# A change to a kernel

A Trainium2 kernel in raw Bass. Each change is traced through the code before it is run; then its result is given, and at the end why.

## The inputs

From the reference program:

~~~python
D_MODEL = 1024
BATCH = 1
SEQ = 512
DEPTH = 1
MEM_LEN = 256
EPS = 1e-6
SSD_HEADS = 16
SSD_HEAD_DIM = 64
SSD_WIDTH = SSD_HEADS * SSD_HEAD_DIM
SSD_GROUPS = 4
SSD_STATE = 128
CONV_WIDTH = 4
SSD_CHUNK = 128
CONV_CH = SSD_WIDTH + 2 * SSD_GROUPS * SSD_STATE
DA_HEADS = 8
DA_HEAD_DIM = 64
DA_V_DIM = 2 * DA_HEAD_DIM
DA_WIDTH = DA_HEADS * DA_V_DIM
Q_BLOCK = 128
NUM_BUCKETS = 32
MAX_DISTANCE = 128
IN_SIZES = (SSD_WIDTH, CONV_CH, SSD_HEADS, DA_WIDTH, DA_WIDTH, DA_WIDTH)
IN_WIDTH = SSD_WIDTH + CONV_CH + SSD_HEADS + 3 * DA_WIDTH
MIX_WIDTH = SSD_WIDTH + DA_WIDTH
CROSS_HEADS = 4
CROSS_HEAD_DIM = D_MODEL // CROSS_HEADS
D_FF = 2816
N_ATTN_HEADS = 8
HEAD_DIM = 64
ATTN_WIDTH = N_ATTN_HEADS * HEAD_DIM
CONV_GROUPS = 8
CONV_WIDTH_2 = 512
CONV_K = 3
D_FF_2 = 4 * D_MODEL
PLE_DIM = 256
SPLIT_SIZES = (ATTN_WIDTH, ATTN_WIDTH, ATTN_WIDTH, CONV_WIDTH_2, CONV_WIDTH_2, CONV_WIDTH_2, D_MODEL, D_MODEL)
D_IN = sum(SPLIT_SIZES)
_drawn_inputs = setup_inputs
def setup_inputs(seed=0):
    out = dict(first_inputs(seed))
    for name, value in second_inputs(seed + 1).items():
        if name != "x":
            out[name + "_2"] = value
    return out
def setup_inputs(seed=0):
    import zlib
    import numpy as np
    out = dict(_drawn_inputs(seed))
    spreads = {}
    factors = {'norm_ffn1_w': 3.701,
     'conv_b': 5.553,
     'd_skip': 5.176,
     'ssd_norm_w': 3.892,
     'subln_w': 4.89,
     'norm_cross_w': 8.0,
     'norm_mem_w': 8.0,
     'norm_ffn2_w': 6.735,
     'g_ple_2': 23.659}
    for name, (base, spread) in spreads.items():
        noise = np.random.default_rng([zlib.crc32(name.encode()), seed]).standard_normal(out[name].shape)
        drawn = base * np.exp(spread * noise) if base else spread * noise
        out[name] = __import__('jax').numpy.asarray(drawn.astype(out[name].dtype))
    for name, factor in factors.items():
        out[name] = (out[name] * factor).astype(out[name].dtype)
    return out
~~~

## The kernel

This version passes the check below. Parts that the changes do not touch are left out, as marked.

~~~python
from contextlib import ExitStack
import numpy as np
import concourse.bass as bass
from concourse import mybir
F32 = mybir.dt.float32
F32R = mybir.dt.float32r
ALU = mybir.AluOpType
ACT = mybir.ActivationFunctionType
AX_X = mybir.AxisListType.X
ds = bass.ds
P = 128
S = 512
TT = S // P
D = 1024
DC = D // P
FF = 2816
FC = FF // P
ML = 256
# ... lines 19 to 28 left out
AH, AV = 8, 128
# ... lines 30 to 35 left out
STAGES = [
    ("ffn1_in", 2 * FC), ("ffn1_out", 24),
    ("xbc", 16), ("z", 8), ("q", 8), ("k", 8), ("v", 8), ("mix_ssd", 8), ("mix_attn", 8),
# ... lines 39 to 43 left out
TILES = {"ffn1_in": 2 * FC, "ffn1_out": 8, "xbc": 16, "q": 8, "k": 8, "mix_ssd": 8, "mix_attn": 8,
# ... lines 45 to 47 left out
UNIT0, TILE0 = {}, {}
_u = _t = 0
for _name, _n in STAGES:
    UNIT0[_name], TILE0[_name] = _u, _t
    _u += _n
    _t += TILES.get(_name, 0)
UNITS = _u
assert UNITS % RING == 0 and all(v % 2 == 0 for v in TILE0.values())
OPERANDS = ["load", "ffn1_out", "mix_attn", "co", "ffn2_out", "branch2", "post", "pmlp"]
SUMS = ["load", "ffn1_out", "mix_attn", "co", "ffn2_out", "o2", "post", "down", "pmlp"]
# ... lines 58 to 70 left out
def build(nc, wstream, xT, memT, pT, cols_d, rows_d, wdt_d, relb_d, consts_d, onehot_d, pen_d, out):
    ctx = ExitStack()
    with ctx:
        sems = {}
        def sem(name):
            if name not in sems:
                sems[name] = ctx.enter_context(nc.semaphore(name))
            return sems[name]
        def norm_sem(step):
            return sem(f"norm_{step}")
        def norm_count(step, name, k):
            n = NORMS.index(name)
            more = {"root": 2, "row": 1}.get(step, 0)
# ... lines 84 to 129 left out
        assert cursor[0] <= REGION_END
        def at(name, kb, shape, dt=F32):
            off = REGION + int(kb * 1024)
            size = int(np.prod(shape)) * 4
            assert off + size <= REGION_END, (name, off + size - REGION_END)
# ... lines 135 to 191 left out
        def in_gx(name, kb, shape):
            assert kb * 1024 + int(np.prod(shape)) * 4 <= 2 * DC * S * 4
# ... lines 194 to 215 left out
        m_T = at("m_T", 16, [DC, ML])
# ... lines 217 to 250 left out
        y_o2 = at("y_o2", 0, [DC, S])
        pn_t = at("pn_t", 38, [S])
        post_sq = at("post_sq", 56, [DC, S])
        up_hi = at("up_hi", 16, [HC, S], F32R)
        up_lo = at("up_lo", 48, [HC, S], F32R)
        f_acc = at("f_acc", 80, [DC, S])
        up_t = at("up_t", 0, [S])
        up_a = at("up_a", 2, [S])
        p_T = at("p_T", 4, [2, S])
        p_hi = at("p_hi", 8, [2, S], F32R)
        p_lo = at("p_lo", 12, [2, S], F32R)
        proj = at("proj", 16, [DC, S])
        ple_t = at("ple_t", 32, [S])
        ple_g = at("ple_g", 34, [S])
        ple_o = at("ple_o", 36, [DC, S])
        bank = [ctx.enter_context(nc.psum_tensor(f"bank{i}", [P, S], F32)) for i in range(8)]
        bias_r = nc.dram_tensor("bias_rows", (AH, BIAS_W + 1), F32, kind="Internal").ap()
        bias_t = nc.dram_tensor("bias_spread", (AH, P, BIAS_W + 1), F32, kind="Internal").ap()
        unit_raw = [sem(f"unit_raw{i}") for i in range(RING)]
        unit_hi = sem("unit_hi")
        unit_lo = sem("unit_lo")
        unit_done = sem("unit_done")
        tile_free = sem("tile_free")
        def wait(eng, s, value):
            if not isinstance(value, int) or value > 0:
                eng.wait_ge(s, value)
        def blocks(eng, n, body, peel=0):
            for i in range(peel):
                body(i)
            if n - peel == 1:
                body(n - 1)
            elif n > peel:
                with eng.Fori(peel, n) as i:
                    body(i)
        SIDE = 28
        KP = KH // 2
        def side_tiles(p, slot):
            n = 2 + 6 * p + 2 * slot
            return tuple(i for i in (n, n + 1) if i < SIDE)
        SIDE_BANK = [1, 0] + [0, 1, 0, 1, 0, 1] + [0, 1, 1, 0, 1, 0] * 3 + [0, 1]
# ... lines 291 to 296 stand in the diff
            for s in range(RING):
                sp.dma_start(w_raw[:, s, :], wstream[s]).then_inc(unit_raw[s], 16)
            with sp.Fori(1, UNITS // RING) as r:
                for s in range(RING):
                    sp.wait_ge(unit_lo, r * RING + (s - RING + 1))
                    sp.dma_start(w_raw[:, s, :], wstream[ds(r * RING + s, 1)].rearrange("a p n -> (a p) n"))\
                      .then_inc(unit_raw[s], 16)
            for m in range(DC):
                sp.wait_ge(sem("out_ready"), m + 1)
                sp.dma_start(out[m * P:(m + 1) * P, :], ple_o[:, m, :]).then_inc(sem("out_stored"), 16)
            sp.wait_ge(sem("out_stored"), 16 * DC)
        @block.gpsimd
        def _(pool):
            def split_unit(r, s):
                pool.wait_ge(unit_hi, r * RING + (s + 1))
                for q in range(4):
                    part = slice(q * UNIT // 4, (q + 1) * UNIT // 4)
                    ins = nc.gpsimd.tensor_tensor(w_lo[:, s, part], w_raw[:, s, part], w_hi[:, s, part].bitcast(F32),
                                                  ALU.subtract)
                ins.then_inc(unit_lo, 1)
            def rounds(a, b):
                with pool.Fori(a, b) as r:
                    for s in range(RING):
                        split_unit(r, s)
            def post_sums(name):
                for m in range(DC):
                    pool.wait_ge(sem("squared"), square_count(name, m + 1))
                    pool.wait_ge(sem("summed"), sum_count(name, m + 1))
                    nc.gpsimd.tensor_tensor(sumsq[:, :], sumsq[:, :], post_sq[:, m, :], ALU.add)\
                      .then_inc(sem("summed"), 1)
            done = 0
            for stage, name in (("up_a", "post"), ("ple2", "pmlp")):
                r = UNIT0[stage] // RING
                rounds(done, r)
                for s in range(RING - 1):
                    split_unit(r, s)
                post_sums(name)
                split_unit(r, RING - 1)
                done = r + 1
            rounds(done, UNITS // RING)
        @block.tensor
        def _(pe):
            def products(slot, blk, dst, rhs, first, last):
                hi = w_hi[:, slot, blk * P:(blk + 1) * P]
                lo = w_lo[:, slot, blk * P:(blk + 1) * P]
# ... lines 342 to 344 left out
            def tiles(stage, rhs, chunks, body, peel=0, ready=None, n=S, hooks=(), banks=2, together=1):
                per = -(-chunks // UC)
                assert (body * per) % RING == 0
                at_block = dict(hooks)
                def block_of(i):
                    start = 0
                    if first(i) and together > 1:
                        start = together
                        pe.wait_ge(tile_free, TILE0[stage])
                        for k in range(chunks):
                            ready(k)
                            for j in range(together):
                                if k == 0:
                                    pe.wait_ge(unit_lo, UNIT0[stage] + j + 1)
                                mm = products((UNIT0[stage] + j) % RING, k, bank[j][:, 0:n], rhs(k), k == 0,
                                              k == chunks - 1)
                                if k == chunks - 1:
                                    mm.then_inc(unit_done, 1)
                        if (together - 1, chunks - 1) in at_block:
                            at_block[(together - 1, chunks - 1)]()
                    for j in range(start, body):
# ... lines 366 to 368 left out
                        for uu in range(per):
                            jj = j * per + uu
                            pe.wait_ge(unit_lo, UNIT0[stage] + i * (body * per) + (jj + 1))
                            kk = range(uu * UC, min(chunks, (uu + 1) * UC))
                            for k in kk:
                                if ready and (first(i) and j == 0):
                                    ready(k)
                                mm = products((UNIT0[stage] + jj) % RING, k - uu * UC, dst, rhs(k),
# ... lines 377 to 379 left out
                            mm.then_inc(unit_done, 1)
                blocks(pe, TILES[stage] // body, block_of, peel)
            def token_group(stage, g, lhs, n_tiles, group, order_of=(2, 3, 4, 5), between=None):
                for u in range(4):
                    U = UNIT0[stage] + 4 * g + u
# ... lines 385 to 398 left out
                    mm.then_inc(unit_done, 1)
# ... lines 400 to 499 left out
            def q_half(n):
                c, half = n // 2, n % 2
                if half == 0:
                    pe.wait_ge(unit_lo, UNIT0["q"] + c + 1)
                    pe.wait_ge(tile_free, TILE0["q"] + c)
                for k in range(4 * half, 4 * half + 4):
                    mm = products((UNIT0["q"] + c) % RING, k, bank[0][:, :], gx(k), k == 0, k == DC - 1)
                if half == 1:
                    mm.then_inc(unit_done, 1)
# ... lines 509 to 531 left out
            pe.wait_ge(tile_free, TILE0["mix_ssd"])
            def ssd_half(h, half):
                if half == 0:
                    pe.wait_ge(unit_lo, UNIT0["mix_ssd"] + h + 1)
                    pe.wait_ge(tile_free, TILE0["mix_ssd"] + h)
                for k in range(4 * half, 4 * half + 4):
                    mm = products((UNIT0["mix_ssd"] + h) % RING, k, bank[1][:, :], (ys_hi[:, k, :], ys_lo[:, k, :]),
                                  k == 0, k == DC - 1)
                if half == 1:
                    mm.then_inc(unit_done, 1)
            def score(h, i, c):
                n = h * 8 + i * 2 + c
                wait(pe, sem("score_read"), n - 2)
                hp = slice(c * 64, c * 64 + 64)
                nc.tensor.matmul(bank[2 + n % 3][:, 0:(i + 1) * P], q_T[hp, h, i * P:(i + 1) * P],
                                 k_T[hp, h, 0:(i + 1) * P], start=True, stop=True).then_inc(sem("score"), 1)
            def turn(h):
                pe.wait_ge(sem("diffed"), h + 1)
                if h > 0:
                    pe.wait_ge(sem("wT_dve"), 2 * h)
                    pe.wait_ge(sem("wT_act"), h)
                for j in range(TT):
                    for i in range(j, TT):
                        base = 2 * P * (j == 3)
                        mm = nc.tensor.transpose(
                            bank[5 + min(j, 2)][:, base + (i - j) * P:base + (i - j + 1) * P],
                            prob[:, h % 2, 0, P * (i * (i + 1) // 2 + j):P * (i * (i + 1) // 2 + j + 1)], ident)
                mm.then_inc(sem("turned"), 1)
            def values(h):
                pe.wait_ge(sem("wT_dve"), 2 * (h + 1))
                pe.wait_ge(sem("wT_act"), h + 1)
                wait(pe, sem("o_copied"), h)
                off = 0
                for j in range(TT):
                    w = S - j * P
                    mm = nc.tensor.matmul(bank[0][:, j * P:S], v_tok[:, j, h * AV:(h + 1) * AV],
                                          w_T[:, off:off + w], start=(j == 0), stop=(j == TT - 1),
                                          skip_group_check=True)
                    off += w
                mm.then_inc(sem("o_mm"), 1)
            def head_stat(h):
                pe.wait_ge(sem("o_squared"), h + 1)
                for t in range(TT):
                    mm = nc.tensor.matmul(bank[7][:, 384 + h * TT + t:385 + h * TT + t], o_sq[:, t * P:(t + 1) * P],
                                          ones[:, 0:1], start=True, stop=True)
                mm.then_inc(sem("o_stat"), 1)
            for h in range(AH + 2):
# ... lines 579 to 600 stand in the diff
                for t in range(TT):
                    mm = nc.tensor.matmul(bank[4 + h % 4][:, t * P:(t + 1) * P],
                                          o_rstd[:, h * TT + t:h * TT + t + 1].to_broadcast([P, P]), ident,
                                          start=True, stop=True)
                mm.then_inc(sem("o_row"), 1)
            def head_ready(k):
                pe.wait_ge(sem("o_lo"), k + 1)
                if k + 4 < AH:
                    factor_row(k + 4)
            for h in range(4):
                factor_row(h)
            tiles("mix_attn", lambda k: (o_hi[:, k, :], o_lo[:, k, :]), DC, 4, peel=1, banks=4, together=3,
                  ready=head_ready)
            def m_stat():
                pe.wait_ge(sem("m_sum"), DC + 1)
                for t in range(MT):
                    mm = nc.tensor.matmul(bank[6][:, t:t + 1], m_sum[:, t * P:(t + 1) * P], ones[:, 0:1],
                                          start=True, stop=True)
                mm.then_inc(sem("m_stat"), 1)
            def m_rows():
                pe.wait_ge(sem("m_col"), 1)
                for t in range(MT):
                    mm = nc.tensor.matmul(bank[6][:, t * P:(t + 1) * P], m_rstd[:, t:t + 1].to_broadcast([P, P]),
                                          ident, start=True, stop=True)
                mm.then_inc(sem("m_rowed"), 1)
            tiles("ck", lambda k: (m_hi[:, k, :], m_lo[:, k, :]), DC, 4, peel=1, n=ML,
                  ready=lambda k: pe.wait_ge(sem("m_lo"), k + 1),
                  hooks=(((0, 7), m_stat), ((1, 7), m_rows)))
            for g in range(2):
                token_group("cv", g, (m_hi, m_lo), MT, 16 + 2 * g)
            tiles("cq", gx, DC, 4, peel=1, ready=gx_ready("mix_attn"), hooks=norm_hooks("n_cross", "mix_attn"))
            pe.wait_ge(tile_free, TILE0["co"])
            pe.wait_ge(sem("token_free"), 20)
            def x_score(n):
                hd, i = n // TT, n % TT
                wait(pe, sem("x_exp"), n - 2)
                for e in range(2):
                    mm = nc.tensor.matmul(bank[2 + n % 3][:, 0:ML], qx_T[:, 2 * hd + e, i * P:(i + 1) * P],
                                          kx_T[:, 2 * hd + e, :], start=(e == 0), stop=(e == 1))
                mm.then_inc(sem("x_score"), 1)
# ... lines 641 to 670 left out
            def side(n):
                pe.wait_ge(unit_lo, UNIT0["conv2"] + n + 1)
# ... lines 673 to 675 left out
                for k in range(DC):
                    mm = products((UNIT0["conv2"] + n) % RING, k, bank[SIDE_BANK[n]][:, :], gx(k), k == 0,
                                  k == DC - 1)
                mm.then_inc(unit_done, 1)
# ... lines 680 to 741 left out
            with pe.Fori(0, 2) as i:
                for j in range(4):
                    pe.wait_ge(unit_lo, UNIT0["branch2"] + i * 4 + (j + 1))
# ... lines 745 to 749 left out
                    mm.then_inc(unit_done, 1)
# ... lines 751 to 769 left out
            def project(j):
                pe.wait_ge(unit_lo, UNIT0["proj2"] + j + 1)
# ... lines 772 to 776 left out
                mm.then_inc(unit_done, 1)
# ... lines 778 to 787 left out
        def _(act):
# ... lines 789 to 793 left out
            def round_unit(v, j):
# ... lines 795 to 801 left out
                wait(act, unit_done, v - RING + 1)
                nc.scalar.copy(w_hi[:, j, :], w_raw[:, j, :]).then_inc(unit_hi, 1)
            def ahead(stage, i, per_block, j):
                u = UNIT0[stage] + j + RING - 1
                if isinstance(i, int):
                    round_unit(u + i * per_block, u % RING)
                else:
                    round_unit((i * per_block + u, i * (per_block // RING * 16) + 16 * (u // RING + 1)), u % RING)
# ... lines 810 to 823 left out
            def residual_stage(stage, weight, per, body=4, peel=0, beside=None):
                def block_of(i):
                    for j in range(body):
                        for uu in range(per):
                            ahead(stage, i, body * per, j * per + uu)
# ... lines 829 to 833 left out
            def just_round(stage, per_block=4):
                def block_of(i):
                    for j in range(per_block):
                        ahead(stage, i, per_block, j)
                blocks(act, dict(STAGES)[stage] // per_block, block_of)
            def token_evac(stage, g, dst, scale, n_tiles, func, factor, between=None):
                act.wait_ge(*factor)
                for u in range(4):
                    ahead(stage, 0, 4, 4 * g + u)
                    if between:
                        between(4 * g + u)
                act.wait_ge(unit_done, UNIT0[stage] + 4 * g + 4)
# ... lines 846 to 848 left out
            def ffn(name, norm_name, weight, out_peel=0):
                def block_of(i):
                    for j in range(2):
                        c = i * 2 + j
                        if not (first(i) and j == 1):
                            ahead(f"{name}_in", i, 4, 2 * j)
                        if first(i) and j == 0:
                            norm(norm_name)
                            for uu in (1, 2):
                                ahead(f"{name}_in", i, 4, uu)
                        act.wait_ge(tile_free, TILE0[f"{name}_in"] + c * 2 + 1)
                        nc.scalar.activation(ff_silu[:, :], ff_gate[:, :], ACT.Silu).then_inc(sem("ffn_silu"), 1)
                        if not (first(i) and j == 0):
                            ahead(f"{name}_in", i, 4, 2 * j + 1)
# ... lines 863 to 866 left out
            def final_residual():
                def block_of(i):
                    for j in range(4):
                        for uu in range(3):
                            ahead("ffn2_out", i, 12, 3 * j + uu)
# ... lines 872 to 911 left out
            def xbc(x_part):
                def block_of(i):
                    for j in range(4):
                        c = i * 4 + j
                        ahead("xbc", i, 4, j)
# ... lines 917 to 938 left out
            for n in range(TT * SG + 2):
                if n < TT * SG:
                    t, g, b = n // SG, n % SG, n % 2
                    if n % 2 == 1:
                        ahead("q", 0, 4, n // 2)
# ... lines 944 to 950 left out
                    nc.scalar.activation(decay[:, b, :, :], seg[:, b, :, :], ACT.Exp, scale=-1.0)\
                      .then_inc(sem("decayed"), 1)
                if n > 1:
                    t, g = (n - 2) // SG, (n - 2) % SG
                    act.wait_ge(sem("cell_done"), n - 1)
                    wait(act, sem("y_squared"), n - 2)
                    nc.scalar.activation(ysq_tmp[:, :], z_tok[:, t, g * 256:(g + 1) * 256], ACT.Square,
                                         accum_out=y_sq[:, n - 2:n - 1]).then_inc(sem("y_squared"), 1)
            act.wait_ge(sem("y_squared"), TT * SG)
            nc.scalar.activation(y_root[:, :], y_sq[:, :], ACT.Sqrt, bias=eps_col[:, :], scale=1.0 / 256)\
              .then_inc(sem("y_rooted"), 1)
            def load_bias(h):
                act.dma_start(bias_h[h % 2][:, :], bass.AP(bias_t.tensor, h * P * (BIAS_W + 1) + P - 1, [[BIAS_W, P], [1, S]]))\
                   .then_inc(sem(f"bias_in{h % 2}"), 16)
            act.wait_ge(sem("summed"), sum_count("ffn1_out", DC + 1))
            act.wait_ge(sem("bias_spread"), 16)
            load_bias(0)
            load_bias(1)
            just_round("k")
            v_factor = (norm_sem("col"), norm_count("col", "n_mix", 1))
            def round_y(j):
                act.wait_ge(sem("ys_turned"), j + 1)
                nc.scalar.activation(ys_hi[:, j, :], bank[6 + j % 2][:, :], ACT.Copy,
                                     scale=col("ssd_norm_w", j)).then_inc(sem("ys_hi"), 1)
            for g in range(2):
                token_evac("v", g, v_tok, rstd_col, TT, ACT.Copy, v_factor, between=round_y)
            act.wait_ge(sem("lam_dots"), 2)
            nc.scalar.activation(lam[:, 2:4], lam[:, 0:2], ACT.Exp).then_inc(sem("lam_exp"), 1)
            def exps(h, n0, n1):
                for n in range(n0, n1):
                    i, c = n // 2, n % 2
                    act.wait_ge(sem("score_read"), h * 8 + n + 1)
                    seg = prob[:, h % 2, c, P * (i * (i + 1) // 2):P * ((i + 1) * (i + 2) // 2)]
                    nc.scalar.activation(seg, seg, ACT.Exp, bias=amin[:, h % 2, c * 4 + i:c * 4 + i + 1], scale=-1.0,
                                         accum_out=rsum[:, h % 2, c * 4 + i:c * 4 + i + 1])\
                      .then_inc(sem("exped"), 1)
            for h in range(AH + 1):
                if h < AH:
                    exps(h, 0, 3)
                if h > 0:
# ... lines 991 to 998 stand in the diff
                if h > 0:
# ... lines 1000 to 1010 stand in the diff
            def memory_tile(m):
                if m == 0:
                    act.wait_ge(sem("m_in"), 16)
                act.wait_ge(sem("m_sum"), m + 1)
                nc.scalar.activation(m_sq[:, :], m_T[:, m, :], ACT.Square).then_inc(sem("m_square"), 1)
                nc.scalar.activation(m_hi[:, m, :], m_T[:, m, :], ACT.Copy, scale=col("norm_mem_w", m))\
                  .then_inc(sem("m_hi"), 1)
            residual_stage("mix_attn", "norm_cross_w", 1, body=8, peel=1, beside=memory_tile)
            act.wait_ge(sem("m_stat"), 1)
            nc.scalar.activation(m_root[:, :], bank[6][:, 0:MT], ACT.Sqrt, bias=eps_col[:, :], scale=1.0 / D)\
              .then_inc(sem("m_root"), 1)
            just_round("ck")
            act.wait_ge(sem("m_col"), 1)
            for g in range(2):
                token_evac("cv", g, vx, m_rstd, MT, ACT.Copy, (sem("m_col"), 1))
            for j in range(8):
                ahead("cq", 0, 4, j)
                if j == 0:
                    norm("n_cross")
            for n in range(XH * TT + 4):
                if n < XH * TT:
                    act.wait_ge(sem("x_min"), n + 1)
                    wait(act, sem("x_turned"), n - 3)
                    nc.scalar.activation(px[:, n % 4, :], bank[2 + n % 3][:, 0:ML], ACT.Exp,
                                         bias=xmin[:, n:n + 1], scale=-1.0, accum_out=xsum[:, n:n + 1])\
                      .then_inc(sem("x_exp"), 1)
                if n > 3 and (n - 4) % TT == TT - 1:
                    for e in range(2):
                        c = 2 * ((n - 4) // TT) + e
                        act.wait_ge(sem("ox_mm"), c + 1)
                        nc.scalar.copy(ox_hi[:, c, :], bank[7 - 6 * e][:, :]).then_inc(sem("ox_hi"), 1)
            residual_stage("co", "norm_ffn2_w", 1)
            ffn("ffn2", "n_ffn2", None)
            ahead("qk2", 0, 4, 0)
            norm("n_fin", 2)
            act.wait_ge(sem("n_fin_var"), 1)
            nc.scalar.activation(fin[:, 16:20], fin[:, 0:4], ACT.Sqrt, bias=eps_col[:, :])\
              .then_inc(norm_sem("root"), 1)
            nc.scalar.activation(fin[:, 20:24], fin[:, 8:12], ACT.Sqrt).then_inc(norm_sem("root"), 1)
            for j in range(1, 8):
                ahead("qk2", 0, 4, j)
            token_evac("v2", 0, v2_tok, rstd_col, TT, ACT.Copy, (norm_sem("col"), norm_count("col", "n_fin", 1)))
            def side(n):
                ahead("conv2", 0, SIDE, n)
# ... lines 1055 to 1100 left out
            with act.Fori(0, 2) as i:
                for j in range(4):
                    ahead("branch2", i, 4, j)
# ... lines 1104 to 1106 left out
            def o2_block(i):
                for j in range(4):
                    ahead("o2", i, 4, j)
# ... lines 1110 to 1123 left out
            def up_stage(stage, half):
                def block_of(i):
                    for j in range(4):
                        c = i * 4 + j
                        if not (first(i) and half == 0 and j in (1, 2)):
                            ahead(stage, i, 4, j)
                        if first(i) and j == 0 and half == 0:
                            norm("n_mlp")
                            for uu in (1, 2):
                                ahead(stage, i, 4, uu)
# ... lines 1134 to 1143 left out
            def down_block(i):
                for j in range(4):
                    m = i * 4 + j
                    ahead("down_b", i, 8, 2 * j)
                    ahead("down_b", i, 8, 2 * j + 1)
# ... lines 1149 to 1153 left out
            for j in range(3):
                ahead("proj2", 0, 4, j)
            norm("n_pmlp")
            ahead("proj2", 0, 4, 3)
            post("pmlp", "g_ple_2")
            for m in range(DC):
                if m not in (1, 2):
                    ahead("ple2", 0, 4, m)
                if m == 0:
                    norm("n_ple")
                    ahead("ple2", 0, 4, 1)
                    ahead("ple2", 0, 4, 2)
# ... lines 1166 to 1168 left out
        def _(dve):
# ... lines 1170 to 1186 left out
            def add_square(stage, m):
                dve.wait_ge(sem("squared"), square_count(stage, m + 1))
                dve.wait_ge(sem("summed"), sum_count(stage, m + 1))
                nc.vector.tensor_tensor(sumsq[:, :], sumsq[:, :], square[:, :], ALU.add).then_inc(sem("summed"), 1)
            def add_square2(m):
                dve.wait_ge(sem("squared2"), m + 1)
                dve.wait_ge(sem("summed2"), m + 1)
                nc.vector.tensor_tensor(sumsq2[:, :], sumsq2[:, :], square2[:, :], ALU.add)\
# ... lines 1195 to 1200 left out
            def residual_stage(stage, weight, per, alpha, norm_name, body=4, peel=0, beside=None, banks=2):
                start_sums()
                def block_of(i):
                    for j in range(body):
                        m = i * body + j
                        dve.wait_ge(unit_done, UNIT0[stage] + m * per + per)
                        nc.vector.scalar_tensor_tensor(out=tile_of(x, m), in0=bank[j % banks][:, :], scalar=alpha,
                                                       in1=tile_of(x, m), op0=ALU.mult, op1=ALU.add)\
# ... lines 1209 to 1214 left out
            def scaled_tiles(stage, dst, count, scale=None, body=4, row=None, first=0):
                def block_of(i):
                    for j in range(body):
                        c = i * body + j
                        dve.wait_ge(unit_done, UNIT0[stage] + first + c + 1)
# ... lines 1220 to 1228 left out
            def ffn(name, norm_name, weight):
                def block_of(i):
                    for j in range(2):
                        c = i * 2 + j
                        T, U = TILE0[f"{name}_in"] + 2 * c, UNIT0[f"{name}_in"] + 2 * c
                        if first(i) and j == 0:
                            norm(norm_name)
                        dve.wait_ge(unit_done, U + 1)
                        nc.vector.tensor_tensor(ff_gate[:, :], bank[2 * j][:, :], rstd_row[:, :], ALU.mult)\
                          .then_inc(tile_free, 1)
                        dve.wait_ge(unit_done, U + 2)
# ... lines 1240 to 1255 left out
                def out_block(i):
                    for j in range(4):
                        m = i * 4 + j
                        xm = tile_of(x, m)
                        dve.wait_ge(unit_done, UNIT0["ffn2_out"] + m * 3 + 3)
                        nc.vector.scalar_tensor_tensor(out=xm, in0=bank[j % 2][:, :], scalar=0.5, in1=xm,
                                                       op0=ALU.mult, op1=ALU.add).then_inc(tile_free, 1)
# ... lines 1263 to 1294 left out
            def conv_block(i):
                for j in range(4):
# ... lines 1297 to 1299 left out
                    dve.wait_ge(unit_done, UNIT0["xbc"] + c + 1)
# ... lines 1301 to 1305 left out
                    nc.vector.tensor_scalar(conv_acc[:, :], conv_in[:, 0:S], col_at("conv_w", c),
                                            col_at("conv_b", c), ALU.mult, ALU.add).then_inc(sem("xbc_conv"), 1)
                    for k in range(1, 4):
                        dve.wait_ge(sem("xbc_conv"), c * 4 + k)
                        nc.vector.scalar_tensor_tensor(out=conv_acc[:, :], in0=conv_in[:, k:k + S],
                                                       scalar=col_at("conv_w", c + 16 * k), in1=conv_acc[:, :],
                                                       op0=ALU.mult, op1=ALU.add).then_inc(sem("xbc_conv"), 1)
# ... lines 1313 to 1318 left out
            for t in range(TT):
                ins = nc.vector.scalar_tensor_tensor(out=dt_pre[:, t, :], in0=bank[6][:, t * SH:(t + 1) * SH],
                                                     scalar=rstd_col[:, t:t + 1], in1=bias,
                                                     op0=ALU.mult, op1=ALU.add)
# ... lines 1323 to 1365 left out
            def ssd_back(n):
# ... lines 1367 to 1375 left out
                nc.vector.tensor_tensor(y_b[:, :, :], r4(bank[4 + b][:, 0:256]), y_a[:, :, :], ALU.add)\
                  .then_inc(sem("y_step"), 1)
                if t > 0:
# ... lines 1379 to 1381 left out
                    nc.vector.tensor_tensor(y_b[:, :, :], y_b[:, :, :], y_c[:, :, :], ALU.add)\
# ... lines 1383 to 1385 left out
                    nc.vector.tensor_tensor(state[:, g, :, :], r4(bank[6 + b][:, 0:256]), state[:, g, :, :],
                                            ALU.add)
# ... lines 1388 to 1393 left out
            for n in range(TT * SG + 1):
                if n < TT * SG:
                    ssd_front(n)
                if n % 2 == 1:
                    c = n // 2
                    dve.wait_ge(unit_done, UNIT0["q"] + c + 1)
                    nc.vector.scalar_tensor_tensor(out=q_T[:, c, :], in0=bank[0][:, :], scalar=-0.125,
                                                   in1=rstd_row[:, :], op0=ALU.mult, op1=ALU.mult)\
                      .then_inc(tile_free, 1)
                if n > 0:
                    ssd_back(n - 1)
            dve.wait_ge(sem("y_rooted"), 1)
            link(nc.vector.reciprocal(y_rstd[:, :], y_root[:, :]))
            def scale_y(n):
                t, g = n // SG, n % SG
                z = z_tok[:, t, g * 256:(g + 1) * 256]
                nc.vector.tensor_scalar(z, z, y_rstd[:, n:n + 1], None, ALU.mult).then_inc(sem("y_norm"), 1)
            for c in range(8):
                dve.wait_ge(unit_done, UNIT0["k"] + c + 1)
                nc.vector.tensor_tensor(k_T[:, c, :], bank[c % 2][:, :], rstd_row[:, :], ALU.mult).then_inc(tile_free, 1)
                scale_y(2 * c)
                scale_y(2 * c + 1)
            for j in range(DC):
                dve.wait_ge(sem("ys_hi"), j + 1)
                nc.vector.scalar_tensor_tensor(out=ys_lo[:, j, :], in0=bank[6 + j % 2][:, :],
                                               scalar=col("ssd_norm_w", j), in1=ys_hi[:, j, :].bitcast(F32),
                                               op0=ALU.mult, op1=ALU.subtract).then_inc(sem("ys_lo"), 1)
            dve.wait_ge(unit_done, UNIT0["mix_ssd"])
            r = lambda n: rows[:, ROWS[n]:ROWS[n] + SHD]
            for n, (a, b) in enumerate((("lambda_q1", "lambda_k1"), ("lambda_q2", "lambda_k2"))):
                nc.vector.tensor_tensor_reduce(lam_tmp[:, :], r(a), r(b), 1.0, 0.0, ALU.mult, ALU.add,
                                               lam[:, n:n + 1]).then_inc(sem("lam_dots"), 1)
                dve.wait_ge(sem("lam_dots"), n + 1)
            link(nc.vector.tensor_scalar(subln[:, :], col("subln_w", 0), 1.0 - LAMBDA_INIT, None, ALU.mult))
            dve.wait_ge(sem("lam_exp"), 1)
            link(nc.vector.tensor_tensor(lam[:, 4:5], lam[:, 3:4], lam[:, 2:3], ALU.subtract))
            link(nc.vector.tensor_scalar(lam[:, 5:6], lam[:, 4:5], -LAMBDA_INIT, None, ALU.add))
            def combine(h):
                b = h % 2
                dve.wait_ge(sem("exped"), 8 * (h + 1))
                nc.vector.scalar_tensor_tensor(out=o_eps[:, h * TT:(h + 1) * TT], in0=rsum[:, b, 0:4], scalar=EPS,
                                               in1=rsum[:, b, 0:4], op0=ALU.mult, op1=ALU.mult)
                link(nc.vector.reciprocal(rrec[:, b, 4:8], rsum[:, b, 4:8]))
                link(nc.vector.scalar_tensor_tensor(out=ratio[:, b, :], in0=rrec[:, b, 4:8], scalar=lam[:, 5:6],
                                                    in1=rsum[:, b, 0:4], op0=ALU.mult, op1=ALU.mult))
                for i in range(TT):
                    a, e = P * (i * (i + 1) // 2), P * ((i + 1) * (i + 2) // 2)
                    p0, p1 = prob[:, b, 0, a:e], prob[:, b, 1, a:e]
# ... lines 1442 to 1447 stand in the diff
                dve.wait_ge(sem("score"), 8 * h + n + 1)
                nc.vector.tensor_tensor_reduce(
                    prob[:, h % 2, c, P * (i * (i + 1) // 2):P * ((i + 1) * (i + 2) // 2)],
                    bank[2 + (8 * h + n) % 3][:, 0:w], bias_h[h % 2][:, S - w:S], 1.0, -NEG, ALU.add, ALU.min,
                    amin[:, h % 2, c * 4 + i:c * 4 + i + 1]).then_inc(sem("score_read"), 1)
            for h in range(AH + 1):
                if h < AH:
                    dve.wait_ge(sem(f"bias_in{h % 2}"), 16 * (h // 2 + 1))
                    if h >= 2:
                        dve.wait_ge(sem("turned"), h - 1)
                    for n in range(3):
                        biased(h, n)
                if h > 0:
                    combine(h - 1)
                if h < AH:
                    for n in range(3, 8):
                        biased(h, n)
                if h > 0:
                    dve.wait_ge(sem("turned"), h)
                    wait(dve, sem("o_mm"), h - 1)
                    nc.vector.tensor_copy(w_T[:, S:S + 384], bank[6][:, 0:384]).then_inc(sem("wT_dve"), 1)
# ... lines 1469 to 1483 stand in the diff
                    wait(dve, sem("o_lo"), h - 1)
                    nc.vector.scalar_tensor_tensor(out=o_nrm[:, h % 2, :], in0=o_un[:, h, :], scalar=subln[:, :],
                                                   in1=bank[4 + h % 4][:, :], op0=ALU.mult, op1=ALU.mult)\
                      .then_inc(sem("o_nrmd"), 1)
                if h > 0:
                    dve.wait_ge(sem("o_hi"), h)
                    nc.vector.tensor_tensor(o_lo[:, h - 1, :], o_nrm[:, (h - 1) % 2, :],
                                            o_hi[:, h - 1, :].bitcast(F32), ALU.subtract).then_inc(sem("o_lo"), 1)
            nc.vector.memset(m_sum[:, :], 0.0).then_inc(sem("m_sum"), 1)
            def memory_tile(m):
                dve.wait_ge(sem("m_square"), m + 1)
                dve.wait_ge(sem("m_sum"), m + 1)
                nc.vector.tensor_tensor(m_sum[:, :], m_sum[:, :], m_sq[:, :], ALU.add).then_inc(sem("m_sum"), 1)
                dve.wait_ge(sem("m_hi"), m + 1)
                nc.vector.scalar_tensor_tensor(out=m_lo[:, m, :], in0=m_T[:, m, :], scalar=col("norm_mem_w", m),
                                               in1=m_hi[:, m, :].bitcast(F32), op0=ALU.mult, op1=ALU.subtract)\
                  .then_inc(sem("m_lo"), 1)
            residual_stage("mix_attn", "norm_cross_w", 1, 1.0, "n_cross", body=8, peel=1, beside=memory_tile,
                           banks=4)
            dve.wait_ge(sem("m_root"), 1)
            nc.vector.reciprocal(m_rstd[:, :], m_root[:, :]).then_inc(sem("m_col"), 1)
            dve.wait_ge(sem("m_rowed"), 1)
            link(nc.vector.tensor_copy(m_row[:, :], bank[6][:, 0:ML]))
            scaled_tiles("ck", kx_T, 8, row=m_row)
            norm("n_cross")
            scaled_tiles("cq", qx_T, 8, scale=-0.0625)
            for n in range(XH * TT + 5):
                if n > 2 and (n - 3) % TT == TT - 1 and n - 3 < XH * TT:
                    hd = (n - 3) // TT
                    dve.wait_ge(sem("x_turned"), n - 2)
                    wait(dve, sem("ox_mm"), 2 * hd)
                    for kk in range(MT):
                        nc.vector.tensor_copy(pxT[:, kk, :], bank[5 + kk][:, :]).then_inc(sem("x_pT"), 1)
                if n < XH * TT:
                    dve.wait_ge(sem("x_score"), n + 1)
                    nc.vector.tensor_reduce(xmin[:, n:n + 1], bank[2 + n % 3][:, 0:ML], AX_X, ALU.min)\
                      .then_inc(sem("x_min"), 1)
                if 0 < n <= XH * TT:
                    k = n - 1
                    dve.wait_ge(sem("x_exp"), k + 1)
# ... lines 1524 to 1531 left out
            link(nc.vector.tensor_scalar(fin[:, 8:12], root_col[:, 0:4], EPS, None, ALU.add))
# ... lines 1533 to 1544 left out
            for c in range(4):
                dve.wait_ge(unit_done, UNIT0["qk2"] + c + 1)
# ... lines 1547 to 1549 left out
            for c in range(4):
                dve.wait_ge(unit_done, UNIT0["qk2"] + 4 + c + 1)
# ... lines 1552 to 1554 left out
            def side(n):
                dve.wait_ge(unit_done, UNIT0["conv2"] + n + 1)
# ... lines 1557 to 1568 left out
                if n % 3 == 1:
# ... lines 1570 to 1572 left out
                    for k in (1, 2):
                        link(nc.vector.scalar_tensor_tensor(out=cacc[:, :], in0=cprod[:, k:k + S],
                                                            scalar=col("w_conv_2", 4 * k + c), in1=cacc[:, :],
                                                            op0=ALU.mult, op1=ALU.add))
# ... lines 1577 to 1579 left out
            diag = {j: S * bk + o for j, (bk, o) in {0: (0, 0), 1: (1, 0), 3: (1, 3 * P), 2: (2, 0)}.items()}
# ... lines 1581 to 1628 left out
            with dve.Fori(0, 2) as i:
                for j in range(4):
                    c = i * 4 + j
                    dve.wait_ge(unit_done, UNIT0["branch2"] + c + 1)
# ... lines 1633 to 1638 left out
                    nc.vector.tensor_tensor(br_m[:, :], br_a[:, :], br_b[:, :], ALU.add).then_inc(sem("mixed"), 1)
# ... lines 1640 to 1643 left out
            def o2_block(i):
                for j in range(4):
                    m = i * 4 + j
                    dve.wait_ge(unit_done, UNIT0["o2"] + m + 1)
# ... lines 1648 to 1650 left out
            def post(name, norm_name, weight, next_weight, src, next_norm):
                if norm_name == "n_post":
                    norm(norm_name)
                for m in range(DC):
# ... lines 1655 to 1657 left out
                    nc.vector.tensor_tensor(x[:, m, :], x[:, m, :], pn_t[:, :], ALU.add)\
# ... lines 1659 to 1665 left out
            def up_stage(stage, half):
                def block_of(i):
                    for j in range(4):
# ... lines 1669 to 1671 left out
                        dve.wait_ge(unit_done, UNIT0[stage] + c + 1)
# ... lines 1673 to 1683 left out
            def down_block(i):
                for j in range(4):
                    m = i * 4 + j
                    dve.wait_ge(unit_done, UNIT0["down_a"] + m * 2 + 2)
# ... lines 1688 to 1695 left out
            def down_block_b(i):
                for j in range(4):
                    m = i * 4 + j
                    fm = tile_of(f_acc, m)
                    dve.wait_ge(unit_done, UNIT0["down_b"] + m * 2 + 2)
                    nc.vector.tensor_tensor(fm, bank[j % 2][:, :], fm, ALU.add).then_inc(tile_free, 1)
                    add_square("down", m)
            blocks(dve, 2, down_block_b)
            def copy_projection(m):
                dve.wait_ge(unit_done, UNIT0["proj2"] + m // 2 + 1)
# ... lines 1706 to 1714 left out
            for m in range(DC):
                dve.wait_ge(unit_done, UNIT0["ple2"] + m + 1)
# ... lines 1717 to 1720 left out
                nc.vector.tensor_tensor(ple_o[:, m, :], ple_o[:, m, :], x[:, m, :], ALU.add)\
# ... lines 1722 to 1746 left out
def kernel(**inputs):
    import concourse.bacc as bacc
    from concourse.bass_utils import run_bass_kernel_spmd
    v = {k: np.asarray(a) for k, a in inputs.items()}
# ... lines 1751 to 1776 left out
    assert stream.shape[0] == UNITS
# ... lines 1778 to 1786 left out
    arrays = {
        "wstream": stream, "xT": v["x"][0].T, "memT": v["mem"][0].T, "pT": v["p_2"][0, 0].T,
# ... lines 1789 to 1801 left out
~~~

## The check

Each version is built for the chip and then run in the instruction-level simulator with its race detector on. The run must end, and the outputs must be finite and agree with the reference within bounds. A version can fail by a data race, a semaphore race, a deadlock, NaN or inf, wrong values, a read of memory that it has not written, or a refusal by the build. The simulator fills memory that was never written with NaN and refuses most reads of bytes that still belong to an earlier tile.

## Change 1, to the kernel above

~~~diff
--- before.py
+++ after.py
@@ -291,6 +291,14 @@
         def side_before(n):
             same = [i for i in range(n) if SIDE_BANK[i] == SIDE_BANK[n]]
             return same[-1] + 1 if same else 0
+        HALVES = {(0, 0): 1, (0, 1): 1, (1, 0): 1, (2, 0): 1, (3, 0): 1, (3, 1): 1, (4, 0): 1, (5, 0): 1, (6, 0): 1,
+                  (7, 0): 1, (7, 1): 1, (8, 0): 2, (8, 1): 1, (9, 0): 1, (9, 1): 1}
+        assert sum(HALVES.values()) == 16
+        def halves_at(h, slot):
+            first_ = sum(n for k, n in HALVES.items() if k < (h, slot))
+            return range(first_, first_ + HALVES.get((h, slot), 0))
+        def units_done_in(h):
+            return [n // 2 for slot in range(2) for n in halves_at(h, slot) if n % 2 == 1]
         block = ctx.enter_context(nc.Block())
         @block.sync
         def _(sp):
@@ -579,22 +587,22 @@
                 if h < AH:
                     for n in range(3):
                         score(h, n // 2, n % 2)
-                if h < AH - 1:
-                    ssd_half(h, 0)
-                elif h == AH:
-                    ssd_half(AH - 1, 0)
-                    ssd_half(AH - 1, 1)
+                for n in halves_at(h, 0):
+                    ssd_half(n // 2, n % 2)
                 if 0 < h <= AH:
                     turn(h - 1)
                 if h < AH:
                     for n in range(3, 8):
                         score(h, n // 2, n % 2)
-                    if h < AH - 1:
-                        ssd_half(h, 1)
+                if h <= AH:
+                    for n in halves_at(h, 1):
+                        ssd_half(n // 2, n % 2)
                 if 0 < h <= AH:
                     values(h - 1)
                 if h > 1:
                     head_stat(h - 2)
+            for n in halves_at(AH + 1, 1):
+                ssd_half(n // 2, n % 2)
             pe.wait_ge(sem("o_col"), 1)
             def factor_row(h):
                 wait(pe, sem("o_nrmd"), h - 3)
@@ -991,8 +999,9 @@
                     act.wait_ge(sem("turned"), h)
                     wait(act, sem("o_mm"), h - 1)
                     nc.scalar.copy(w_T[:, 0:S], bank[5][:, :]).then_inc(sem("wT_act"), 1)
+                for m in [0] * (h == 0) + [u + 1 for u in (units_done_in(h - 1) if h > 0 else []) if u < AH - 1]:
+                    ahead("mix_ssd", 0, 4, m)
                 if h < AH:
-                    ahead("mix_ssd", 0, 4, h)
                     exps(h, 3, 8)
                 if h + 2 < AH:
                     load_bias(h + 2)
@@ -1000,11 +1009,13 @@
                     act.wait_ge(sem("o_copied"), h)
                     wait(act, sem("o_stat"), h - 1)
                     nc.scalar.activation(o_sq[:, :], o_un[:, h - 1, :], ACT.Square).then_inc(sem("o_squared"), 1)
-            act.wait_ge(unit_done, UNIT0["mix_attn"])
-            act.dma_start(m_T[:, :, :], memT.rearrange("(m p) s -> p m s", p=P)).then_inc(sem("m_in"), 16)
             act.wait_ge(sem("o_mean"), 1)
             nc.scalar.activation(o_root[:, :], o_root[:, :], ACT.Sqrt)\
               .then_inc(sem("o_rooted"), 1)
+            for m in [u + 1 for h in (AH, AH + 1) for u in units_done_in(h) if u < AH - 1]:
+                ahead("mix_ssd", 0, 4, m)
+            act.wait_ge(unit_done, UNIT0["mix_attn"])
+            act.dma_start(m_T[:, :, :], memT.rearrange("(m p) s -> p m s", p=P)).then_inc(sem("m_in"), 16)
             for h in range(AH):
                 act.wait_ge(sem("o_nrmd"), h + 1)
                 nc.scalar.copy(o_hi[:, h, :], o_nrm[:, h % 2, :]).then_inc(sem("o_hi"), 1)
@@ -1442,6 +1453,9 @@
                     ins = nc.vector.scalar_tensor_tensor(out=p0, in0=p1, scalar=ratio[:, b, i:i + 1], in1=p0,
                                                          op0=ALU.mult, op1=ALU.add)
                 ins.then_inc(sem("diffed"), 1)
+            def add_ssd(m):
+                dve.wait_ge(unit_done, UNIT0["mix_ssd"] + m + 1)
+                nc.vector.tensor_tensor(x[:, m, :], bank[1][:, :], x[:, m, :], ALU.add).then_inc(tile_free, 1)
             def biased(h, n):
                 i, c = n // 2, n % 2
                 w = (i + 1) * P
@@ -1469,15 +1483,15 @@
                     nc.vector.tensor_copy(w_T[:, S + 384:NB], bank[7][:, 0:384]).then_inc(sem("wT_dve"), 1)
                     dve.wait_ge(sem("o_mm"), h)
                     nc.vector.tensor_copy(o_un[:, h - 1, :], bank[0][:, :]).then_inc(sem("o_copied"), 1)
-                if h != AH - 1:
-                    m = min(h, AH - 1)
-                    dve.wait_ge(unit_done, UNIT0["mix_ssd"] + m + 1)
-                    nc.vector.tensor_tensor(x[:, m, :], bank[1][:, :], x[:, m, :], ALU.add).then_inc(tile_free, 1)
+                for m in units_done_in(h):
+                    add_ssd(m)
             dve.wait_ge(sem("o_stat"), AH)
             nc.vector.scalar_tensor_tensor(out=o_root[:, :], in0=bank[7][:, 384:384 + TT * AH], scalar=1.0 / AV,
                                            in1=o_eps[:, :], op0=ALU.mult, op1=ALU.add).then_inc(sem("o_mean"), 1)
             dve.wait_ge(sem("o_rooted"), 1)
             nc.vector.reciprocal(o_rstd[:, :], o_root[:, :]).then_inc(sem("o_col"), 1)
+            for m in units_done_in(AH + 1):
+                add_ssd(m)
             for h in range(AH + 1):
                 if h < AH:
                     dve.wait_ge(sem("o_row"), h + 1)
~~~

### Trace

**Step 1. The hunks in order.**
- Hunk 1 (setup): new `HALVES`, `halves_at`, `units_done_in`. Python integers only.
- Hunk 2 (tensor queue, head loop): the 16 `ssd_half` calls move to slots given by `HALVES`; slot 1 of h = 9 runs after the loop. Touches bank 1 and `unit_lo`, `tile_free`, `unit_done`.
- Hunk 3 (scalar queue, loop): `ahead("mix_ssd", 0, 4, m)` is issued in new iterations. Touches `w_hi`, `w_raw`, `unit_hi`, `unit_done`.
- Hunk 4 (scalar queue, after the loop): the last `ahead` calls and the `m_T` DMA move behind the `o_root` square root.
- Hunk 5 (vector queue): `add_ssd(m)` is defined with the old wait, add and `tile_free` increment.
- Hunk 6 (vector queue): `add_ssd` runs per `units_done_in(h)`, and for h = 9 after `o_col`.

**Step 2. The table by hand.** The values add to 16: fourteen ones and one two, so the assert holds. Half n belongs to unit n // 2. Walking the keys in order:
- (0,0) n=0, (0,1) n=1, (1,0) n=2, (2,0) n=3.
- (3,0) n=4, (3,1) n=5, (4,0) n=6, (5,0) n=7.
- (6,0) n=8, (7,0) n=9, (7,1) n=10.
- (8,0) n=11 and 12, (8,1) n=13, (9,0) n=14, (9,1) n=15.

An odd n ends a unit, so `units_done_in` gives 0:[0], 2:[1], 3:[2], 5:[3], 7:[4], 8:[5,6], 9:[7], and an empty list for 1, 4 and 6. Every half is issued once: slot 0 for h = 0 to 9, slot 1 for h ≤ 8 in the loop, and n=15 after it.

**Step 3. Scalar queue: are the weights rounded in time?** `ahead` with stage offset m rounds unit m + RING - 1 of the stage, behind `wait(act, unit_done, v - RING + 1)`, which is `unit_done` ≥ UNIT0 + m. The definition of `RING` is left out; `assert (body * per) % RING == 0` with body 4 and per 1 makes it divide 4. Taking 4, offset 0 at h=0 rounds unit 3, and offsets 1, 2, 3, 4, 5 come at h = 1, 3, 4, 6, 8, rounding units 4 to 8. Offset 1 at h=1 waits for unit 0 done, which n=1 gives in tensor iteration 0. Unit 5 is rounded at h=3 and unit 6 at h=4, both ahead of their first halves at tensor h=7 and h=8. Each offset's wait names a unit that the tensor queue finishes in an earlier iteration, so the weight path does not stall by itself. Offsets 6 and 7 follow the loop, behind `o_mean`.

**Step 4. Tensor queue against `tile_free`, early trips.** In `ssd_half`, half 0 of unit h has `pe.wait_ge(tile_free, TILE0["mix_ssd"] + h)`. The printed increment that brings the counter there is the one in `add_ssd`, so unit c starts only after adds 0 to c-1. The vector queue places those adds at the end of its iteration, behind `dve.wait_ge(sem("turned"), h)` and `dve.wait_ge(sem("o_mm"), h)` when h > 0.
- Unit 1, n=2 at (1,0): needs add 0, at the end of vector h=0, where no `turned` or `o_mm` wait stands. It needs the scores of head 0, issued in tensor h=0. This is met.
- Unit 2, n=4 at (3,0): needs add 1, at the end of vector h=2, behind `o_mm` ≥ 2. The second increment is `values(1)`, issued in tensor h=2. This is met.
- Unit 3, n=6 at (4,0): needs add 2 in vector h=3, behind `values(2)` in tensor h=3. This is met.
- Unit 4, n=8 at (6,0): needs add 3 in vector h=5, behind `values(4)` in tensor h=5. This is met.

**Step 5. Unit 5, n=10 at (7,1).** Does its wait need something issued later on the tensor queue? It asks for `tile_free` ≥ TILE0 + 5, thus add 4. `units_done_in(7)` is [4], so add 4 is in vector iteration h=7, at its end. Ahead of it in that queue stands `dve.wait_ge(sem("o_mm"), h)` with h=7. The seventh `o_mm` increment belongs to `values(6)`, which the tensor loop issues at h=7 through `if 0 < h <= AH: values(h - 1)`. That line stands below the slot 1 loop `for n in halves_at(h, 1): ssd_half(n // 2, n % 2)` in the same iteration.

So the tensor queue stops in slot 1 of h=7, waiting for add 4; add 4 stands behind `o_mm` ≥ 7 on the vector queue; and `values(6)` stands behind the stopped wait on the tensor queue. Waits are executed in each queue's program order, so neither side can move past.

**Step 6. Can another increment break the cycle?** A surplus of `tile_free` is the only exit. Before the head loop `pe.wait_ge(tile_free, TILE0["mix_ssd"])` takes the running total, and `TILE0` is the sum of the tile counts. From there on the vector head loop increments `tile_free` only in `add_ssd`; its other printed increments are `score_read`, `diffed`, `wT_dve`, `o_copied`. The scalar loop increments none. In the code before the change, unit h waited for adds 0 to h-1 made in earlier vector iterations, and the `o_mm` of those iterations had been issued, so the same counter closed there without a surplus. At the stop adds 0 to 3 are done and the counter is TILE0 + 4, one short.

**Step 7. The same shape at (8,0).** Half n=12 opens unit 6 and needs add 5, which is in vector h=8 behind `turned` ≥ 8. That is `turn(7)`, issued in tensor h=8 below slot 0. It is a second cycle of the same kind, reached only if the first were passed. (9,0) with n=14 needs add 6 in vector h=8, whose `values(7)` comes in tensor h=8, so that one closes.

**Step 8. Remaining places, briefly.** Bank 1 is written by the next unit only after the `tile_free` of its previous add, and the add follows `unit_done`, so no collision is seen there before the stop. The add's operands are one PSUM tensor, `bank[1]`, and one SBUF tensor, `x`; the Trainium skill's page on PSUM allows at most one PSUM tensor input for VectorE, so this is legal. The `m_T` DMA still waits for `unit_done` ≥ UNIT0["mix_attn"], now later in the queue.

**Step 9. Weighing.** The cycle of step 5 is made of printed waits on in-order queues and does not depend on timing. It comes before step 7's cycle and before anything in hunk 4. No earlier race or illegal operand turned up in heads 0 to 6. The forecast is that the run stops in head iteration 7, with the tensor queue on `tile_free`, the vector queue on `o_mm`, and the other queues waiting behind them.

Verdict before the run: it deadlocks (chance of passing: 3 in 100).

### Result

The version deadlocked.

~~~text
DeadlockException: Deadlock detected!
simulate(): machine quiescent with 42 timeline(s) still parked — deadlock:
  core 0 I-12176: parked on SemWait { wait: SyncWait { sync_type: semaphore, id: 148, ant_name: Some("o_mm"), wait_mode: sem_ge_imm, wait_value: Some(7), wait_reg: None }, receive_overhead_ns: 7 }
  core 0 I-14154: parked on SemWait { wait: SyncWait { sync_type: semaphore, id: 105, ant_name: Some("unit_lo"), wait_mode: sem_ge_reg, wait_value: None, wait_reg: Some("SP_tmp_203") }, receive_overhead_ns: 0 }
  core 0 I-270: parked on SemWait { wait: SyncWait { sync_type: semaphore, id: 104, ant_name: Some("unit_hi"), wait_mode: sem_ge_reg, wait_value: None, wait_reg: Some("Pool_tmp_267") }, receive_overhead_ns: 35 }
[cut]
~~~

## Trying a fix

Step 5 found this fault: the message's `o_mm` wait for 7 is the vector queue's at h=7, ahead of add 4. Step 7's twin lies at (8,0). A unit must open in a later iteration than its predecessor's add; the `HALVES` table alone supplies that.

~~~diff
--- before.py
+++ after.py
@@ -293,5 +293,5 @@
             return same[-1] + 1 if same else 0
         HALVES = {(0, 0): 1, (0, 1): 1, (1, 0): 1, (2, 0): 1, (3, 0): 1, (3, 1): 1, (4, 0): 1, (5, 0): 1, (6, 0): 1,
-                  (7, 0): 1, (7, 1): 1, (8, 0): 2, (8, 1): 1, (9, 0): 1, (9, 1): 1}
+                  (6, 1): 1, (7, 0): 1, (7, 1): 1, (8, 0): 1, (8, 1): 1, (9, 0): 1, (9, 1): 1}
         assert sum(HALVES.values()) == 16
         def halves_at(h, slot):
~~~

Units 4 to 7 now occupy iterations 6 to 9, one each, so adds 4, 5 and 6 fall in vector iterations 6, 7 and 8, before units 5, 6 and 7 open. The sum stays 16. Scalar offsets 5 and 6 move to h=7 and h=8, and offset 7 stays after the loop; each waits for a unit finished earlier. The remaining risk is a fault behind the deadlock, in the moved `m_T` load or left-out lines. Chance of passing: 88 in 100.

The patched version passed the check.

The pass confirms that reordering the `HALVES` slots clears the stop; the patched version was not run on a chip. It cures the fault. It gives up the spacing of units 4 to 7, which now fill both slots of trips 6 to 9. By the code, slot 0 adds ahead of the `turned` wait would also serve. "A unit must open in a later iteration" is too wide: add 0, at h = 0, has no `o_mm` wait ahead.

## Why change 1 failed

The rule comes from the code: a wait must not need work queued behind it, directly or through another in-order queue. Before the change, unit h's predecessor add stood in vector trip h - 1 or earlier, and the `values` call that the add stood behind, where there was one, was issued in a tensor trip already finished. The placement of the halves gave that order.

A chip would hang too: the Trainium skill's page on debugging hangs lists an unsatisfiable set of semaphore waits as a cause.

The trace in hindsight. The forecast of a deadlock was right. Step 5 decided it and holds, and the printed wait value agrees. Step 3 took `RING` as 4 without seeing its definition; the finding does not rest on it. Step 7's second cycle, at (8, 0), was not reached in the failing run. The patched version lacks it: n = 12 and 13 fill trip 8, and add 5 stands in vector trip 7. The result settles step 6's doubt, since no surplus of `tile_free` freed the tensor queue.

To carry over. When work on one in-order queue moves to another slot, find for each moved wait the instruction that feeds it, list the waits ahead of that instruction on its own queue, and check that none needs work queued behind the moved wait.
